# A change to a kernel

A Trainium2 kernel in raw Bass. Each change is traced through the code before it is run; then its result is given, and at the end why.

## The inputs

From the reference program:

~~~python
D_MODEL = 1024
BATCH = 1
SEQ = 256
DEPTH = 2
N_MEM = 256
DN_HEADS = 4
DN_DK = 128
DN_DV = 128
DN_CONV = 4
DN_CHUNK = 64
SWA_HEADS = 8
SWA_KV_HEADS = 2
SWA_DH = 64
WINDOW = 128
XA_HEADS = 4
XA_DH = 128
D_FF = 2816
N_BRANCH = 3
BRANCH_W = 512
DEEPNORM_ALPHA = (2 * DEPTH) ** 0.25
DEEPNORM_BETA = (8 * DEPTH) ** -0.25
LN_EPS = 1e-5
RMS_EPS = 1e-6
NEG_INF = -1e30
IN_SPLITS = (DN_HEADS * DN_DK, DN_HEADS * DN_DK, DN_HEADS * DN_DV, DN_HEADS, DN_HEADS,
             DN_HEADS * DN_DV, SWA_HEADS * SWA_DH, SWA_KV_HEADS * SWA_DH, SWA_KV_HEADS * SWA_DH,
             XA_HEADS * XA_DH, N_BRANCH * D_MODEL)
D_IN = sum(IN_SPLITS)
VALUE_SEGMENTS = (2, 8)
GROUP_WIDTH = D_MODEL // 4
N_GROUPS = 5
MIX_WIDTH = N_GROUPS * GROUP_WIDTH
POOL_WINDOWS = (2, 4, 8, 16)
POOL_CH = GROUP_WIDTH // len(POOL_WINDOWS)
CONV_WIDTH = 31
SHORT_CONV_WIDTH = 3
DIFF_HEADS = 4
DIFF_HEAD_DIM = GROUP_WIDTH // (2 * DIFF_HEADS)
MEM_HEADS = 4
Q_BLOCK = 128
PEER_HEADS = 8
def setup_inputs(seed=0):
    out = dict(first_inputs(seed))
    for name, value in second_inputs(seed + 1).items():
        if name != "x":
            out[name + "_2"] = value
    return out
def setup_inputs(seed=0):
    import zlib
    import numpy as np
    out = dict(_drawn_inputs(seed))
    spreads = {}
    factors = {'mem': 4.434,
     'mem_ln_g': 8.0,
     'mem_ln_b': 8.0,
     'dn_a_log': 2.8,
     'dn_norm_w': 8.0,
     'swa_sinks': 8.0,
     'w_mem_kv': 3.291,
     'conv_ln_g_2': 5.393,
     'conv_ln_b_2': 5.619,
     'diff_qk_norm_2': 5.92,
     'diff_subln_2': 6.026,
     'mem_norm_2': 4.252,
     'mem_qk_norm_2': 4.002,
     'group_norm_2': 2.775,
     'norm_ffn_2': 7.8}
    for name, (base, spread) in spreads.items():
        noise = np.random.default_rng([zlib.crc32(name.encode()), seed]).standard_normal(out[name].shape)
        drawn = base * np.exp(spread * noise) if base else spread * noise
        out[name] = __import__('jax').numpy.asarray(drawn.astype(out[name].dtype))
    for name, factor in factors.items():
        out[name] = (out[name] * factor).astype(out[name].dtype)
    return out
~~~

## The kernel

This version passes the check below. Parts that the changes do not touch are left out, as marked.

~~~python
import math
from contextlib import ExitStack
import numpy as np
import concourse.bass as bass
from concourse import mybir
F32 = mybir.dt.float32
U32 = mybir.dt.uint32
ALU = mybir.AluOpType
ACT = mybir.ActivationFunctionType
AX = mybir.AxisListType
P = 128
D = 1024
KC = D // P
T = 256
TT = T // P
# ... lines 16 to 78 left out
    def __init__(self, sem, per_layer, before=0):
        self.sem, self.per_layer, self.before = sem, per_layer, before
    def at(self, layer, n):
        return layer * self.per_layer + (self.before + n)
class Steps:
    def __init__(self, eng, sem):
        self.eng, self.sem, self.n = eng, sem, 0
    def did(self, instruction):
        instruction.then_inc(self.sem, 1)
        self.n += 1
    def join(self):
        self.eng.wait_ge(self.sem, self.n)
def signals_of(nc, stack, prefix=""):
    def sem(name):
        return stack.enter_context(nc.semaphore(prefix + name))
    def sig(name, per_layer, before=0):
        return Signal(sem(name), per_layer, before)
    def in_turn(name, *counts):
        one, at, all_ = sem(name), 0, sum(counts)
        parts = []
        for n in counts:
            parts.append(Signal(one, all_, at))
            at += n
        return parts
    return sem, sig, in_turn
def first_block(nc, stack, bank, x_tok, x_in, x_rows, stream, wba, params, mem_rows, mem_ln, ln_rows, consts):
    sem, sig, in_turn = signals_of(nc, stack)
    with ExitStack() as ctx:
# ... lines 107 to 116 left out
        prm_all = sb("prm", DEPTH, PRM_COLS)
# ... lines 118 to 159 left out
        sm = sb("sm", 8, 16)
# ... lines 161 to 299 left out
        def tensor(pe, during_last):
# ... lines 301 to 487 left out
            for l in range(DEPTH):
# ... lines 489 to 517 left out
                def project(w):
                    weights = slab(l, WIN_AT + w)
                    out = bank[STREAM_BANK[w]]
                    if w < BANKS:
                        pe.wait_ge(mem_evac.sem, mem_evac.at(l, 4))
                    else:
                        pe.wait_ge(stream_free[STREAM_BANK[w]].sem, stream_free[STREAM_BANK[w]].at(l, STREAM_USE[w]))
                    if w != 12:
                        two_tiles(out, weights, x).then_inc(slab_done.sem, 1)
                        return
                    for k in range(KC):
                        mm(out[:, 0:T], weights[:, k, :], x[:, k, :], start=(k == 0), stop=(k == KC - 1))
                    for tt in range(TT):
                        for k in range(KC):
                            last = mm(out[:, T + tt * P:T + tt * P + P], x[:, k, tt * P:tt * P + P],
                                      weights[:, KC + k, :], start=(k == 0), stop=(k == KC - 1))
                    last.then_inc(slab_done.sem, 1)
# ... lines 535 to 807 left out
        def scalar(act, step, during_last):
# ... lines 809 to 812 left out
            def root(l, n, tt):
                act.wait_ge(ln_var.sem, ln_var.at(l, 2 * n + tt + 1))
                fn(sd[:, tt, 0:1], mv[:, tt, 1:2], ACT.Sqrt, bias=eps[:, 0:1]).then_inc(ln_std.sem, 1)
# ... lines 816 to 820 left out
            def by_channel(l, n, tt, dst, gain, shift):
                act.wait_ge(zT_done.sem, zT_done.at(l, 2 * n + tt + 1))
                for c in range(KC // 2, KC):
                    last = fn(dst[:, c, tt * P:tt * P + P], bank[LN_BANK + 1][:, (c % 4) * P:(c % 4) * P + P], ACT.Identity,
                              bias=shift[:, c:c + 1], scale=gain[:, c:c + 1])
# ... lines 826 to 831 left out
            def ffn_by_seven(l, f, at):
                for j in range(GU_SLABS):
                    act.wait_ge(gu_done.sem, gu_done.at(l, f * FC + j + 1))
                    fn(outputs_of((l, f), j)[:, 7, :], bank[W_X[j % BANKS]][:, 0:P], ACT.Copy).then_inc(p1_copied.sem, 1)
# ... lines 836 to 850 left out
                fn(product_sums((l, f))[0], bank[W_ACC[1]][:, :], ACT.Copy).then_inc(p1_copied.sem, 1)
                root_table()
            def keys_of(s, b):
                fn(kmem[:, 2 * s:2 * s + 2, :].rearrange("p h t -> p (h t)"), bank[b][:, :],
                   ACT.Copy).then_inc(mem_evac.sem, 1)
# ... lines 856 to 859 left out
            for l in range(DEPTH):
                prm = prm_all[:, l]
# ... lines 862 to 874 left out
                for mt in range(TT):
                    fn(vmem[:, mt, :], bank[V_BANKS[l][mt]][:, :], ACT.Copy).then_inc(mem_evac.sem, 1)
# ... lines 877 to 884 left out
                fn(tiny[:, 2, :], tiny[:, 2, :], ACT.Exp, scale=-1.0).then_inc(a_exp.sem, 1)
# ... lines 886 to 889 left out
                def projected(w):
                    act.wait_ge(slab_done.sem, slab_done.at(l, WIN_AT + w + 1))
                    return bank[STREAM_BANK[w]]
# ... lines 893 to 912 left out
                fn(egl[:, :, :], gsm[:, :, 2 * HEADS:4 * HEADS], ACT.Exp).then_inc(g_exps.sem, 1)
                for tt in range(TT):
                    act.wait_ge(dec_diff.sem, dec_diff.at(l, tt + 1))
                    fn(qdec[:, tt].rearrange("p h c -> p (h c)"), bank[3 + tt][:, :],
                       ACT.Exp).then_inc(qdec_exp.sem, 1)
                for tt in range(TT):
                    act.wait_ge(dec_diff.sem, dec_diff.at(l, tt + 1))
                    fn(dec[:, tt], dec[:, tt], ACT.Exp).then_inc(dec_exp.sem, 1)
# ... lines 921 to 923 left out
                for i in range(4):
                    act.wait_ge(l2_done.sem, l2_done.at(l, i + 1))
                    fn(sq[:, 2 * i:2 * i + 2, :].rearrange("p c t -> p (c t)"), bank[3 + i][:, :], ACT.Sqrt,
                       bias=eps[:, 1:2]).then_inc(l2_std.sem, 1)
# ... lines 928 to 945 left out
                def copy_left(lev):
                    for tt in range(TT):
                        act.wait_ge(lq_done.sem, lq_done.at(l, 2 * lev + tt + 1))
                        fn(Q[:, tt].rearrange("p h c -> p (h c)"), bank[3 + tt][:, :],
                           ACT.Copy).then_inc(lq_copied.sem, 1)
                def xa_exps(h):
                    act.wait_ge(xa_max.sem, xa_max.at(l, h + 1))
                    for qt in range(TT):
                        n = 2 * h + qt
                        fn(prob[:, n * T:n * T + T], bank[ATT[h % 2]][:, qt * T:qt * T + T], ACT.Exp,
                           bias=sm[:, 1, n:n + 1], scale=P ** -0.5,
                           accum_out=sm[:, 2, n:n + 1]).then_inc(xa_exp.sem, 1)
                def xa_copy(h):
                    act.wait_ge(xa_t.sem, xa_t.at(l, h + 1))
                    fn(probT[:, 4 * h:4 * h + 4, :].rearrange("p b q -> p (b q)"), bank[ATT[h % 2]][:, :],
                       ACT.Copy).then_inc(xa_tc.sem, 1)
                def xa_branch(pair):
                    act.wait_ge(xa_o.sem, xa_o.at(l, pair + 1))
                    fn(o_xa[:, 2 * pair:2 * pair + 2, :].rearrange("p h t -> p (h t)"), bank[ATT[pair]][:, :],
                       ACT.Copy).then_inc(xa_br.sem, 1)
                def copy_o(tt):
                    act.wait_ge(o_done.sem, o_done.at(l, tt + 1))
                    fn(o_dn[:, :, tt * P:tt * P + P], bank[5][:, :].rearrange("p (h c) -> p h c", h=HEADS),
                       ACT.Copy).then_inc(o_copied.sem, 1)
                def sw_copy(grp):
                    act.wait_ge(sw_t.sem, sw_t.at(l, grp + 1))
                    fn(probT[:, 4 * grp:4 * grp + 4, :].rearrange("p b q -> p (b q)"), bank[ATT[grp % 2]][:, :],
                       ACT.Copy).then_inc(sw_tc.sem, 1)
                def sw_branch(pair):
                    act.wait_ge(sw_o.sem, sw_o.at(l, pair + 1))
                    fn(o_sw[:, 2 * pair:2 * pair + 2, :].rearrange("p h t -> p (h t)"), bank[ATT[pair]][:, :],
                       ACT.Copy).then_inc(sw_br.sem, 1)
# ... lines 978 to 1003 left out
                for tt in range(TT):
                    act.wait_ge(uw_done.sem, uw_done.at(l, tt + 1))
                    fn(u_sb[:, tt].rearrange("p h c -> p (h c)"), bank[3 + tt][:, :],
                       ACT.Copy).then_inc(u_copied.sem, 1)
# ... lines 1008 to 1018 left out
                for h in range(SW_HEADS):
                    for qt in range(TT):
# ... lines 1021 to 1023 left out
                        fn(part, part, ACT.Exp, bias=sm[:, 1, n:n + 1],
                           accum_out=sm[:, 2, n:n + 1]).then_inc(sw_exp.sem, 1)
                fn(sm[:, 5, :], sm[:, 4, :], ACT.Exp).then_inc(sw_exp.sem, 1)
                gate_raw(21)
                for i in range(2):
                    act.wait_ge(o_ms.sem, o_ms.at(l, i + 1))
                    fn(Y[:, i].rearrange("p h c -> p (h c)"), bank[3 + i][:, :], ACT.Sqrt,
                       bias=eps[:, 1:2]).then_inc(o_std.sem, 1)
# ... lines 1032 to 1063 left out
        def vector(dve, step, during_last):
# ... lines 1065 to 1105 left out
            def weight_sums(l, f, at, i):
# ... lines 1107 to 1122 left out
                v.tensor_tensor(t4, b21, t2, ALU.subtract).then_inc(t_ready.sem, 1)
            def x_sums(l, f):
# ... lines 1125 to 1134 left out
                v.tensor_tensor(s3, a11, a21, ALU.subtract).then_inc(xs_ready.sem, 1)
                v.tensor_tensor(s1, a21, a22, ALU.add).then_inc(xs_ready.sem, 1)
                dve.wait_ge(xs_ready.sem, xs_ready.at(l, 4 * f + 2))
                v.tensor_tensor(s2, s1, a11, ALU.subtract).then_inc(xs_ready.sem, 1)
                dve.wait_ge(xs_ready.sem, xs_ready.at(l, 4 * f + 3))
                v.tensor_tensor(s4, a12, s2, ALU.subtract).then_inc(xs_ready.sem, 1)
            def one_pair_sums(l, f, w):
# ... lines 1142 to 1152 left out
                v.tensor_tensor(s4, a12, s2, ALU.subtract).then_inc(hs_ready.sem, 1)
            def pair_sums(l, f, g):
# ... lines 1155 to 1165 left out
                v.tensor_tensor(s4, a12, s2, ALU.subtract).then_inc(hs_ready.sem, 1)
# ... lines 1167 to 1309 left out
            for l in range(DEPTH):
                prm = prm_all[:, l]
# ... lines 1312 to 1372 left out
                v.tensor_tensor(tiny[:, 7, :].rearrange("p (t n) -> p t n", t=TT), gsm[:, :, HEADS:2 * HEADS],
                                gsm[:, :, 0:HEADS], ALU.subtract).then_inc(gsm_copied.sem, 1)
# ... lines 1375 to 1432 left out
                for tt in range(TT):
                    step.did(v.tensor_tensor(Y[:, tt], heads("ident"), lt[:, tt], ALU.subtract))
                    dve.wait_ge(lq_done.sem, lq_done.at(l, tt + 1))
                    v.tensor_tensor(X[:, tt], heads("ident"), bank[3 + tt][:, :].rearrange("p (h c) -> p h c", h=HEADS),
                                    ALU.subtract).then_inc(xy_ready.sem, 1)
# ... lines 1438 to 1472 left out
                v.tensor_tensor(p8, p8, sm[:, 3, 0:8].unsqueeze(2).broadcast_to([P, 8, T]), ALU.mult).then_inc(xa_p.sem, 1)
# ... lines 1474 to 1523 left out
                for qt in range(TT):
                    step.did(v.tensor_reduce(sm[:, 0, SW_HEADS * qt:SW_HEADS * qt + SW_HEADS], parts[qt], AX.X, ALU.max))
                step.join()
                sink = prm[:, SINKS:SINKS + SW_HEADS].unsqueeze(1).broadcast_to([P, TT, SW_HEADS])
                def tiles(r):
                    return sm[:, r, :].rearrange("p (q h) -> p q h", q=TT)
                step.did(v.tensor_tensor(tiles(0), tiles(0), sink, ALU.max))
                step.join()
                step.did(v.tensor_scalar(sm[:, 1, :], sm[:, 0, :], -1.0, None, ALU.mult))
                step.join()
                v.tensor_tensor(tiles(4), sink, tiles(0), ALU.subtract).then_inc(sw_max.sem, 1)
                dve.wait_ge(sw_exp.sem, sw_exp.at(l, 17))
                step.did(v.tensor_tensor(sm[:, 6, :], sm[:, 2, :], sm[:, 5, :], ALU.add))
                step.join()
                step.did(v.reciprocal(sm[:, 7, :], sm[:, 6, :]))
                step.join()
                for qt in range(TT):
                    r = sm[:, 7, SW_HEADS * qt:SW_HEADS * qt + SW_HEADS].unsqueeze(2).broadcast_to(
# ... lines 1542 to 1546 left out
                step.did(v.reciprocal(flatY, flatY))
                step.join()
                step.did(v.scalar_tensor_tensor(flat_o, flat_o, prm[:, NORM_W:NORM_W + 1], flatY, ALU.mult, ALU.mult))
# ... lines 1550 to 1570 left out
        def gpsimd(pool, step):
            g = nc.gpsimd
            for l in range(DEPTH):
                for n in range(3):
                    pool.wait_ge(gb_loaded.sem, gb_loaded.at(l, 16 * (n + 1)))
                    for tt in range(1 if n == 1 else TT):
# ... lines 1577 to 1579 left out
                        part = slice(HALF if final else 0, D)
# ... lines 1581 to 1586 left out
GT = GROUP // P
N_GROUPS = 5
EPS2 = 1e-6
POOL_EDGE = 8
TAPS = 31
FIRST_TAPS = 16
S_TAPS = 3
DF_HEADS, DF_DH = 4, 32
MA_HEADS, MA_DH = 4, 64
PEER_HEADS, KEYS, TOPK = 8, 128, 16
EXPERTS = KEYS * KEYS
# ... lines 1598 to 1604 stand in the diff
OUT_ORDER = (G_POOL, G_DIFF, G_MEM, G_SHORT, G_CONV)
OUT_BANK = ((0, 1), (5, 6))
MIX_USES = 12
S_OUT = 12
OUT2_BLOCKS = N_GROUPS * GT * KC
OUT2_SLABS = OUT2_BLOCKS // BLOCKS
LAST_OUT = OUT2_SLABS - 1
S_WQ = S_OUT + LAST_OUT - 1
SLABS2 = S_WQ + HELD_FROM
# ... lines 1614 to 1639 left out
POOL_RCOUNT = ALIBI + DF_HEADS * TT * T
# ... lines 1641 to 1654 left out
M_POOLW, M_PW = _cols(GT * P), _cols(GT * GT * P)
M_COLS = _AT
def second_block(nc, stack, bank, x_tok, stream, params, mem_rows, consts, keys, ffn_rows, peer_uv, out, rows_by_dve, rows_by_pool,
                 first_ident):
    sem, sig, in_turn = signals_of(nc, stack, "b_")
    with ExitStack() as ctx:
# ... lines 1661 to 1663 left out
        edged = GT * (POOL_EDGE + T + POOL_EDGE)
# ... lines 1665 to 1670 left out
        pooled = sb("pooled", GT, T)
        sm = sb("sm2", 8, 16)
        lam = sb("lam", 8)
# ... lines 1674 to 1691 left out
        prm = sb("prm2", M_COLS)
# ... lines 1693 to 1700 left out
        ds = arena[:, 0:16 * T].rearrange("p (n k) -> p n k", k=T)
# ... lines 1702 to 1705 left out
        sh, sbg, csq, cv = (arena[:, n * T:(n + GT) * T].rearrange("p (a t) -> p a t", t=T) for n in (58, 60, 62, 64))
# ... lines 1707 to 1716 left out
        pp = sb("pp", GT, POOL_EDGE + T + POOL_EDGE)
# ... lines 1718 to 1725 left out
        flat_pp = pp[:, :, :].rearrange("p a t -> p (a t)")
        held = {4: (in_blocks(memh[:, :, :].rearrange("p c t -> p (c t)")),),
                5: (in_blocks(spare[:, 0:4 * P]), in_blocks(spare[:, 4 * P:8 * P]),
                    in_blocks(pooled[:, :, :].rearrange("p a t -> p (a t)")), in_blocks(flat_pp[:, 0:4 * P])),
# ... lines 1730 to 1751 left out
        prm_loaded = sig("prm_loaded", 16)
# ... lines 1753 to 1767 left out
        t_done = sig("t_done", 4)
        xn_dve = sig("xn_dve", 4)
        xn_act = sig("xn_act", 4)
        q0_done = sig("q0_done", 2)
        q0_copied = sig("q0_copied", 1)
        memg_ready = sig("memg_ready", 1)
        stream_free = [sig(f"stream_free{b}", len(range(b, MIX_USES, MIX_BANKS))) for b in range(MIX_BANKS)]
        qk_sq = sig("qk_sq", 4)
        qk_ms = sig("qk_ms", 4)
# ... lines 1777 to 1783 stand in the diff
        do_std = sig("do_std", 1)
        do_ready = sig("do_ready", 1)
        short_ready = sig("short_ready", 1)
        ma_done, mt_done, mo_done = in_turn("ma_by_pe", 4, 4, 1)
        ma_max, ma_ready = in_turn("ma_by_dve", 4, 1)
        ma_exp, mt_copied = in_turn("ma_by_act", 8, 4)
        lam_sums = sig("lam_sums", 1)
        lam_exp = sig("lam_exp", 1)
        pool_ready = sig("pool_ready", 1)
        poolw_done, cmean_done, cvar_done, pw_done = in_turn("conv_by_pe", 1, 1, 1, 1)
        conv_ready, ccentered = in_turn("conv_by_dve", 1, 1)
        csq_ready, cstd = in_turn("conv_by_act", 1, 1)
# ... lines 1796 to 1825 left out
        def early_loads(sp, i):
# ... lines 1827 to 1829 left out
            elif i == 1:
                sp.dma_start(prm[:, :], params[0]).then_inc(prm_loaded.sem, 16)
# ... lines 1832 to 1835 left out
        def sync(sp):
# ... lines 1837 to 1841 left out
            for n in range(RING2, DEPTH * SLABS2 - (HELD_FROM - LAST_HELD_FROM)):
# ... lines 1843 to 1851 left out
                if u == S_OUT:
                    sp.wait_ge(ds_biased.sem, ds_biased.at(l, 2 * DF_HEADS))
# ... lines 1854 to 1857 left out
                if u == S_OUT + 3:
                    sp.wait_ge(pool_ready.sem, pool_ready.at(l, 1))
                    sp.wait_ge(poolw_done.sem, poolw_done.at(l, 1))
# ... lines 1861 to 1886 left out
        def tensor(pe):
# ... lines 1888 to 1925 left out
            for l in range(DEPTH):
                def project(u):
                    if u >= MIX_BANKS:
                        pe.wait_ge(stream_free[u % MIX_BANKS].sem, stream_free[u % MIX_BANKS].at(l, u // MIX_BANKS))
                    if u == S_DV:
                        project_values(l, u, xn)
                        return
                    src = memg if u == S_MEMK else xn
                    two_tiles(bank[u % MIX_BANKS], slab(l, u), src).then_inc(slab_done.sem, 1)
# ... lines 1935 to 1944 left out
                if l == 0:
                    pe.wait_ge(memg_ready.sem, memg_ready.at(l, 1))
                    project(S_MEMK)
# ... lines 1948 to 1980 left out
                def diff_scores(first):
                    j = first // DF_HEADS
                    if j == 0:
                        pe.wait_ge(qk_std.sem, qk_std.at(l, 3))
                    for qt in range(TT):
                        for h in range(DF_HEADS):
                            if j > 0 and qt == 0:
                                pe.wait_ge(ds_biased.sem, ds_biased.at(l, h + 1))
                            rows = slice(DF_DH * h, DF_DH * h + DF_DH)
# ... lines 1990 to 2000 left out
                project(S_GATE)
                head_squares(1, "mean32", 3)
                head_squares(2, "mean32", 4)
                head_squares(0, "mean64", 5)
                project(S_CONV)
                pe.wait_ge(qk_ready.sem, qk_ready.at(l, 2))
                diff_scores(0)
                project(S_UM)
                diff_scores(4)
# ... lines 2010 to 2028 stand in the diff
                        for h in (2 * i, 2 * i + 1):
                            if qt == 0:
                                pe.wait_ge(dt_copied.sem, dt_copied.at(l, h + 1))
                            rows = slice(MA_DH * (h % 2), MA_DH * (h % 2) + MA_DH)
                            last = mm(bank[3 + h][:, qt * T:qt * T + T], qk[rows, 2, i * T + qt * P:i * T + qt * P + P],
# ... lines 2034 to 2039 stand in the diff
                            for kt in range(TT):
                                for h in (2 * i, 2 * i + 1):
                                    half = slice(64 * (h % 2), 64 * (h % 2) + 64)
                                    last = mm(dst[half, i * T + qt * P:i * T + qt * P + P],
                                              values[:, kt * GROUP + 64 * h:kt * GROUP + 64 * h + 64],
                                              pT[:, 4 * h + 2 * qt + kt, :], start=(kt == 0), stop=(kt == TT - 1))
                    return last
                pe.wait_ge(cat_sq.sem, cat_sq.at(l, 1))
                outputs(bank[2], dv, dT).then_inc(do_done.sem, 1)
                group_squares(0)
                project(S_BG)
# ... lines 2051 to 2059 left out
                project(S_CG)
# ... lines 2061 to 2095 left out
                for i in range(GT):
                    for k in range(GT):
                        at = M_PW + (GT * i + k) * P
                        last = mm(bank[2][:, i * T:i * T + T], prm[:, at:at + P], cv[:, k, :],
# ... lines 2100 to 2209 left out
        def mem_scalar(act, step, j):
            fn = nc.scalar.activation
            if j == MEM2_AT:
# ... lines 2213 to 2220 left out
                for tt in range(TT):
                    fn(ss[:, tt, 2:3], ss[:, tt, 1:2], ACT.Exp, scale=-0.5).then_inc(mem_std, 1)
            tt = j - MEM2_T_AT
            if 0 <= tt < TT:
                act.wait_ge(mem_t, tt + 1)
                fn(memh[:, 4:8, tt * P:tt * P + P], bank[4][:, :].rearrange("p (c t) -> p c t", c=4), ACT.Copy).then_inc(mem_copied, 1)
            if j == MEM2_T_AT + 3:
                act.wait_ge(mem_copied, 2 * TT)
                act.wait_ge(prm_loaded.sem, prm_loaded.at(0, 16))
                memory_gain(act, range(KC))
        def memory_gain(act, chunks):
            for c in chunks:
                last = nc.scalar.activation(memg[:, c, :], memh[:, c, :], ACT.Copy, scale=prm[:, M_MEM + c:M_MEM + c + 1])
            if c == KC - 1:
                last.then_inc(memg_ready.sem, 1)
        def scalar(act, step):
            fn = nc.scalar.activation
            def sums(l, n, tt):
# ... lines 2239 to 2245 left out
                step.did(fn(tok[:, tt, :], x_tok[:, tt, :], ACT.Square, accum_out=ss[:, tt, 0:1]))
                step.join()
                fn(ss[:, tt, 1:2], ss[:, tt, 0:1], ACT.Sqrt, bias=eps[:, 0:1], scale=1.0 / D).then_inc(rms_std.sem, 1)
# ... lines 2249 to 2251 left out
            def over_root(l, tt):
                act.wait_ge(r_ready.sem, r_ready.at(l, tt + 1))
                fn(tok[:, tt, HALF:D], x_tok[:, tt, HALF:D], ACT.Copy, scale=ss[:, tt, 2:3]).then_inc(xz_act.sem, 1)
            def by_channel(l, n, tt):
# ... lines 2256 to 2258 left out
                for c in range(4, KC):
                    last = fn(xn[:, c, tt * P:tt * P + P], bank[b][:, (c - 4) * P:(c - 4) * P + P], ACT.Copy,
                              scale=prm[:, gain + c:gain + c + 1])
                last.then_inc(xn_act.sem, 1)
            for l in range(DEPTH):
# ... lines 2264 to 2268 left out
                act.wait_ge(prm_loaded.sem, prm_loaded.at(l, 16))
                def projected(u, l=l):
                    act.wait_ge(slab_done.sem, slab_done.at(l, u + 1))
                    return bank[u % MIX_BANKS]
                def read(instruction, u):
                    instruction.then_inc(stream_free[u % MIX_BANKS].sem, 1)
                def inverse_root(dst, src, signal):
                    step.did(fn(dst, src, ACT.Ln, bias=eps[:, 0:1]))
                    step.join()
                    fn(dst, dst, ACT.Exp, scale=-0.5).then_inc(signal.sem, 1)
                def head_roots(*heads):
                    for n, i, b in heads:
                        act.wait_ge(qk_ms.sem, qk_ms.at(l, n + 1))
                        step.did(fn(sq[:, 2 * i:2 * i + 2, :].rearrange("p c t -> p (c t)"), bank[b][:, :], ACT.Ln, bias=eps[:, 0:1]))
                    step.join()
                    for n, i, b in heads:
                        root = sq[:, 2 * i:2 * i + 2, :].rearrange("p c t -> p (c t)")
                        fn(root, root, ACT.Exp, scale=-0.5).then_inc(qk_std.sem, 1)
# ... lines 2287 to 2292 left out
                def group_logs(*numbers):
                    for n in numbers:
                        act.wait_ge(cat_ms.sem, cat_ms.at(l, n + 1))
                        step.did(fn(group_root(OUT_ORDER[n]), bank[GROUP_BANK[OUT_ORDER[n]]][:, 0:T], ACT.Ln, bias=eps[:, 0:1]))
                def group_exps(*numbers):
                    for n in numbers:
                        root = group_root(OUT_ORDER[n])
                        fn(root, root, ACT.Exp, scale=-0.5).then_inc(cat_std.sem, 1)
                def heads_with_squares(u, i, dst, l=l):
                    src = projected(u, l)
                    fn(sq[:, 2 * i:2 * i + 2, :].rearrange("p c t -> p (c t)"), src[:, :], ACT.Square).then_inc(qk_sq.sem, 1)
                    read(fn(qk[:, dst, :], src[:, :], ACT.Copy), u)
                def values(u, dst, l=l):
                    read(fn(dst, projected(u, l)[:, :], ACT.Copy), u)
                if l == 0:
                    heads_with_squares(S_MEMK, 0, 3)
                    by_channel(l, 0, 0)
                    values(S_MEMV, mv)
                by_channel(l, 0, 1)
                heads_with_squares(S_DQ, 1, 0)
# ... lines 2313 to 2335 stand in the diff
                    fn(cat[:, i, :], bank[2][:, i * T:i * T + T], ACT.Copy, scale=scale)
                    last = fn(group_sq(G_POOL)[:, i * T:i * T + T], bank[2][:, i * T:i * T + T], ACT.Square, scale=scale)
                last.then_inc(cat_sq.sem, 1)
                for h in range(MA_HEADS):
                    act.wait_ge(ma_max.sem, ma_max.at(l, h + 1))
                    for qt in range(TT):
                        n = 2 * h + qt
                        fn(pm[:, n, :], bank[3 + h][:, qt * T:qt * T + T], ACT.Exp, bias=sm[:, 6, n:n + 1],
                           scale=MA_DH ** -0.5, accum_out=sm[:, 7, n:n + 1]).then_inc(ma_exp.sem, 1)
                act.wait_ge(do_done.sem, do_done.at(l, 1))
                fn(sq[:, 0:2, :].rearrange("p c t -> p (c t)"), bank[2][:, :], ACT.Square).then_inc(do_sq.sem, 1)
                fn(cat[:, 4:6, :].rearrange("p c t -> p (c t)"), bank[2][:, :], ACT.Copy).then_inc(do_copied.sem, 1)
                group_inverse(0)
                read(fn(sbg[:, :, :].rearrange("p a t -> p (a t)"), projected(S_BG)[:, :], ACT.Copy), S_BG)
# ... lines 2350 to 2355 left out
                for h in range(MA_HEADS):
                    act.wait_ge(mt_done.sem, mt_done.at(l, h + 1))
                    fn(mT[:, 4 * h:4 * h + 4, :].rearrange("p b q -> p (b q)"), bank[3 + h][:, :],
                       ACT.Copy).then_inc(mt_copied.sem, 1)
                act.dma_start(gffn, ffn_rows[l]).then_inc(gffn_loaded.sem, 16)
                act.wait_ge(cvar_done.sem, cvar_done.at(l, 1))
                step.did(fn(std[:, :], bank[2][:, 0:T], ACT.Ln, bias=eps[:, 0:1]))
                group_logs(1)
                step.join()
                fn(std[:, :], std[:, :], ACT.Exp, scale=-0.5).then_inc(cstd.sem, 1)
                group_exps(1)
                for i in range(GT):
                    act.wait_ge(cscaled.sem, cscaled.at(l, i + 1))
                    fn(cv[:, i, :], cv[:, i, :], ACT.Silu, bias=prm[:, M_CB + i:M_CB + i + 1]).then_inc(csilu.sem, 1)
                act.wait_ge(mo_done.sem, mo_done.at(l, 1))
                fn(cat[:, 8:10, :].rearrange("p c t -> p (c t)"), bank[3][:, :], ACT.Copy)
# ... lines 2372 to 2375 left out
                fn(cat[:, 2:4, :].rearrange("p c t -> p (c t)"), bank[2][:, :], ACT.Copy)
                group_square(G_CONV, bank[2][:, :])
                for n in (2, 3, 4):
                    act.wait_ge(cat_ms.sem, cat_ms.at(l, n + 1))
                    fn(group_root(OUT_ORDER[n]), bank[GROUP_BANK[OUT_ORDER[n]]][:, 0:T], ACT.Sqrt,
                       bias=eps[:, 0:1]).then_inc(cat_std.sem, 1)
                act.dma_start(subk, keys[l]).then_inc(keys_loaded.sem, 16)
                def query0(tt):
                    act.wait_ge(q0_done.sem, q0_done.at(l, tt + 1))
                    return fn(qall[:, 0, :, tt * P:tt * P + P], bank[0][:, :].rearrange("p (j t) -> p j t", j=2)[:, :, tt * P:tt * P + P],
                              ACT.Copy)
                def query(h):
# ... lines 2388 to 2391 left out
                    fn(qall[:, h].rearrange("p j t -> p (j t)"), bank[h % BANKS][:, :], ACT.Copy).then_inc(wq_copied.sem, 1)
                def softmax_exp(h, tt):
                    act.wait_ge(best_ready.sem, best_ready.at(l, h * TT + tt + 1))
                    fn(gate[:, h % 2, tt, :], best[:, tt, :], ACT.Exp, bias=gsum[:, h % 2, tt, 0:1],
                       accum_out=gsum[:, h % 2, tt, 1:2]).then_inc(gate_exp.sem, 1)
# ... lines 2397 to 2404 left out
                for n in range(GATHERS):
# ... lines 2406 to 2416 left out
                    if n == PER_HEAD and l < DEPTH - 1:
                        act.dma_start(prm[:, :], params[l + 1]).then_inc(prm_loaded.sem, 16)
                    if l < DEPTH - 1:
                        if n == GAIN_AT:
                            act.wait_ge(prm_loaded.sem, prm_loaded.at(l + 1, 16))
# ... lines 2422 to 2452 left out
        def vector(dve, step):
            v = nc.vector
            stt = v.scalar_tensor_tensor
            def over_root(l, n, tt):
                dve.wait_ge(rms_std.sem, rms_std.at(l, 2 * n + tt + 1))
                v.reciprocal(ss[:, tt, 2:3], ss[:, tt, 1:2]).then_inc(r_ready.sem, 1)
# ... lines 2459 to 2461 left out
                else:
                    stt(tok[:, tt, :], x_tok[:, tt, :], ss[:, tt, 2:3], gffn, ALU.mult, ALU.mult).then_inc(tok_ready.sem, 1)
            def by_channel(l, n, tt):
# ... lines 2465 to 2467 left out
                for c in range(4):
                    last = v.tensor_scalar(xn[:, c, tt * P:tt * P + P], bank[b][:, c * P:c * P + P],
                                           prm[:, gain + c:gain + c + 1], None, ALU.mult)
# ... lines 2471 to 2476 left out
            for l in range(DEPTH):
# ... lines 2478 to 2480 left out
                dve.wait_ge(prm_loaded.sem, prm_loaded.at(l, 16))
# ... lines 2482 to 2484 left out
                for i in range(2):
                    at = M_LP + 2 * i * DF_DH
                    last = v.tensor_tensor_reduce(junk[:, i * DF_DH:(i + 1) * DF_DH], prm[:, at:at + DF_DH], prm[:, at + DF_DH:at + 2 * DF_DH],
                                                  1.0, 0.0, ALU.mult, ALU.add, lam[:, i:i + 1])
                last.then_inc(lam_sums.sem, 1)
                v_sub = v.tensor_tensor(lam[:, 5:6], prm[:, M_SUB:M_SUB + 1], prm[:, M_1LAM:M_1LAM + 1], ALU.mult)
                step.did(v_sub)
                def over_head_root(n, i, dst, gain):
                    dve.wait_ge(qk_std.sem, qk_std.at(l, n + 1))
                    r = sq[:, 2 * i:2 * i + 2, :].rearrange("p c t -> p (c t)")
                    stt(qk[:, dst, :], qk[:, dst, :], prm[:, gain:gain + 1], r, ALU.mult, ALU.mult).then_inc(qk_ready.sem, 1)
# ... lines 2496 to 2502 left out
                def convolve(dst, src, taps, w, part):
                    for k in part:
                        for i in range(GT):
                            col = prm[:, w + taps * i + k:w + taps * i + k + 1]
                            if k == 0:
                                step.did(v.tensor_scalar(dst[:, i, :], src[:, i, 0:T], col, None, ALU.mult))
                            else:
                                dve.wait_ge(step.sem, step.n - 1)
                                last = stt(dst[:, i, :], src[:, i, k:k + T], col, dst[:, i, :], ALU.mult, ALU.add)
                                if k < part[-1] or i < GT - 1:
                                    step.did(last)
                    return last
                def biased(n):
                    h = n % DF_HEADS
                    dve.wait_ge(ds_done.sem, ds_done.at(l, n + 1))
                    for qt in range(TT):
                        at = ALIBI + (h * TT + qt) * T
                        last = v.tensor_tensor_reduce(ds[:, 2 * n + qt, :], bank[3 + n % 4][:, qt * T:qt * T + T], cst[:, at:at + T],
                                                      DF_DH ** -0.5, -3.0e38, ALU.add, ALU.max, sm[:, 0, 2 * n + qt:2 * n + qt + 1])
                    last.then_inc(ds_biased.sem, 1)
# ... lines 2523 to 2552 stand in the diff
                                             AX.X, ALU.max))
# ... lines 2554 to 2560 stand in the diff
                step.join()
                v.tensor_tensor(pm, pm, sm[:, 5, 8:16].unsqueeze(2).broadcast_to([P, 8, T]), ALU.mult).then_inc(ma_ready.sem, 1)
                def group_scaled(n):
                    g = OUT_ORDER[n]
                    dve.wait_ge(cat_std.sem, cat_std.at(l, n + 1))
                    if n > 1:
                        step.did(v.reciprocal(group_root(g), group_root(g)))
                        step.join()
                    for c in (GT * g, GT * g + 1):
                        last = stt(cat[:, c, :], cat[:, c, :], prm[:, M_GROUP + c:M_GROUP + c + 1], group_root(g), ALU.mult,
# ... lines 2571 to 2575 left out
                stt(cat[:, 4:6, :], cat[:, 4:6, :], lam[:, 5:6], sq[:, 2:4, :], ALU.mult, ALU.mult).then_inc(do_ready.sem, 1)
                dve.wait_ge(cmean_done.sem, cmean_done.at(l, 1))
                dve.wait_ge(conv_ready.sem, conv_ready.at(l, 1))
                v.tensor_tensor(cv[:, :, :], cv[:, :, :], bank[2][:, 0:T].unsqueeze(1).broadcast_to([P, GT, T]),
                                ALU.subtract).then_inc(ccentered.sem, 1)
                dve.wait_ge(slab_done.sem, slab_done.at(l, S_CG + 1))
                dve.wait_ge(stream_free[S_H % MIX_BANKS].sem, stream_free[S_H % MIX_BANKS].at(l, S_H // MIX_BANKS + 1))
                v.tensor_tensor(spad[:, :, S_TAPS // 2:S_TAPS // 2 + T], bank[S_CG % MIX_BANKS][:, :].rearrange("p (a t) -> p a t", a=GT),
                                sh[:, :, :], ALU.mult).then_inc(stream_free[S_CG % MIX_BANKS].sem, 1)
# ... lines 2585 to 2590 left out
                for i in range(GT):
                    stt(cv[:, i, :], cv[:, i, :], prm[:, M_CG + i:M_CG + i + 1], std[:, :], ALU.mult,
# ... lines 2593 to 2628 left out
                def sums_first8(h, tt):
                    step.join()
                    step.did(v.tensor_tensor(cand[:, :, :], top[:, 0, :].unsqueeze(2).broadcast_to([P, TOPK, TOPK]),
                                             top[:, 1, :].unsqueeze(1).broadcast_to([P, TOPK, TOPK]), ALU.add))
# ... lines 2633 to 2657 left out
                def numbers(h, tt):
# ... lines 2659 to 2661 left out
                    stt(idx[:, h % 2, tt, :], pick[:, 0, :], float(KEYS), pick[:, 1, :], ALU.mult, ALU.add).then_inc(idx_ready.sem, 1)
                def places_of_half(part):
# ... lines 2664 to 2679 left out
                    stt(idx[:, 0, 0, some], pick[:, 0, some], float(KEYS), pick[:, 1, some], ALU.mult, ALU.add).then_inc(idx_ready.sem, 1)
# ... lines 2681 to 2768 left out
                if l < DEPTH - 1:
                    dve.wait_ge(prm_loaded.sem, prm_loaded.at(l + 1, 16))
                    by_channel(l + 1, 0, 0)
                sums_of_rows(1)
        def gpsimd(pool, step):
# ... lines 2774 to 2776 left out
            for l in range(DEPTH):
                W = POOL_EDGE + T + POOL_EDGE
                src = stream_free[S_POOL % MIX_BANKS]
                pool.wait_ge(src.sem, src.at(l, S_POOL // MIX_BANKS + 1))
# ... lines 2781 to 2794 left out
                g.tensor_tensor(pooled[:, :, :], pooled[:, :, :], pp[:, :, POOL_EDGE:POOL_EDGE + T], ALU.subtract).then_inc(pool_ready.sem, 1)
# ... lines 2796 to 2838 left out
        for at, name in ((FFN1_AT[l], "ffn1"), (FFN2_AT[l], "ffn2")):
# ... lines 2840 to 2903 left out
        at = {S_POOL: 0, S_CONV: 256, S_GATE: 512, S_DQ: 768, S_DK: 1024, S_H: 1536, S_BG: 1792, S_CG: 2048, S_UM: 2304}
# ... lines 2905 to 2920 left out
        for at, name in ((M_NORM, "norm_mix_2"), (M_MEM, "mem_norm_2"), (M_FFN, "norm_ffn_2"), (M_PSCALE, "pool_scale_2"),
                         (M_CG, "conv_ln_g_2"), (M_CB, "conv_ln_b_2"), (M_GROUP, "group_norm_2")):
            cols = by_partition(a[name][l])
            o[:, at:at + cols.shape[1]] = cols
        for at, name, taps in ((M_DW, "conv_dw_2", TAPS), (M_SW, "sconv_w_2", S_TAPS)):
            o[:, at:at + GT * taps] = np.asarray(a[name][l]).reshape(taps, GT, P).transpose(2, 1, 0).reshape(P, GT * taps)
        for at, g in ((M_DQ, a["diff_qk_norm_2"][l][0]), (M_DK, a["diff_qk_norm_2"][l][1]), (M_SUB, a["diff_subln_2"][l]),
                      (M_MQ, a["mem_qk_norm_2"][l][0]), (M_MK, a["mem_qk_norm_2"][l][1])):
# ... lines 2929 to 2947 left out
        half = [np.minimum(t + w // 2, T) - np.maximum(t - w // 2, 0) for w in (2 << (2 * i), 4 << (2 * i))]
# ... lines 2949 to 2962 left out
        bank = [ctx.enter_context(nc.psum_tensor(f"bank{i}", [P, 512], F32)) for i in range(8)]
# ... lines 2964 to 3006 left out
~~~

## The check

Each version is built for the chip and then run in the instruction-level simulator with its race detector on. The run must end, and the outputs must be finite and agree with the reference within bounds. A version can fail by a data race, a semaphore race, a deadlock, NaN or inf, wrong values, a read of memory that it has not written, or a refusal by the build. The simulator fills memory that was never written with NaN and refuses most reads of bytes that still belong to an earlier tile.

## Change 1, to the kernel above

~~~diff
--- before.py
+++ after.py
@@ -1598,7 +1598,6 @@
 S_MEMK, S_MEMV, S_DQ, S_DK, S_GATE, S_CONV, S_UM, S_POOL, S_DV, S_H, S_BG, S_CG = range(12)
 MIX_BANKS = 2
 G_POOL, G_CONV, G_DIFF, G_SHORT, G_MEM = range(5)
-POOL_COPY_AT = 3
 HELD_FROM = 5
 LAST_HELD_FROM = 4
 REZERO_AT = 192
@@ -1777,7 +1776,8 @@
         qk_std = sig("qk_std", 4)
         qk_ready = sig("qk_ready", 4)
         ds_done, dt_done, do_done, do_ms = in_turn("diff_by_pe", 8, 4, 1, 1)
-        ds_biased, ds_max, da_ready = in_turn("diff_by_dve", 8, 1, 1)
+        ds_biased = sig("ds_biased", 8)
+        ds_max, da_ready = in_turn("diff_by_dve", 2, 1)
         ds_exp, dt_copied = in_turn("diff_by_act", 16, 4)
         do_copied = sig("do_copied", 1)
         do_sq = sig("do_sq", 1)
@@ -2010,19 +2010,13 @@
                 head_squares(3, "mean64", 7)
                 project(S_POOL)
                 project(S_DV)
-                project(S_H)
                 pe.wait_ge(da_ready.sem, da_ready.at(l, 1))
                 for h in range(DF_HEADS):
                     for b in range(4):
                         qt, kt = b // 2, b % 2
                         last = tr(bank[3 + h][:, b * P:b * P + P], ds[:, 2 * h + qt, kt * P:kt * P + P], c_("ident"))
                     last.then_inc(dt_done.sem, 1)
-                pe.wait_ge(prm_loaded.sem, prm_loaded.at(l, 16))
-                pe.wait_ge(pool_ready.sem, pool_ready.at(l, 1))
-                for i in range(GT):
-                    last = mm(bank[2][:, i * T:i * T + T], prm[:, M_POOLW + i * P:M_POOLW + i * P + P], pooled[:, i, :],
-                              start=True, stop=True)
-                last.then_inc(poolw_done.sem, 1)
+                project(S_H)
                 pe.wait_ge(qk_ready.sem, qk_ready.at(l, 4))
                 for i in range(GT):
                     for qt in range(TT):
@@ -2034,6 +2028,12 @@
                                       qk[rows, 3, i * T:i * T + T], start=True, stop=True)
                             if qt == TT - 1:
                                 last.then_inc(ma_done.sem, 1)
+                pe.wait_ge(prm_loaded.sem, prm_loaded.at(l, 16))
+                pe.wait_ge(pool_ready.sem, pool_ready.at(l, 1))
+                for i in range(GT):
+                    last = mm(bank[2][:, i * T:i * T + T], prm[:, M_POOLW + i * P:M_POOLW + i * P + P], pooled[:, i, :],
+                              start=True, stop=True)
+                last.then_inc(poolw_done.sem, 1)
                 def outputs(dst, values, pT):
                     for i in range(GT):
                         for qt in range(TT):
@@ -2313,23 +2313,25 @@
                 heads_with_squares(S_DK, 2, 1)
                 head_roots((0, 1, 3), (1, 2, 4), (2, 0, 5))
                 read(fn(sg[:, :], projected(S_GATE)[:, :], ACT.Sigmoid), S_GATE)
-                heads_with_squares(S_UM, 3, 2)
                 act.wait_ge(lam_sums.sem, lam_sums.at(l, 1))
                 fn(lam[:, 2:4], lam[:, 0:2], ACT.Exp).then_inc(lam_exp.sem, 1)
-                act.wait_ge(ds_max.sem, ds_max.at(l, 1))
-                for n in range(16):
-                    fn(ds[:, n, :], ds[:, n, :], ACT.Exp, bias=sm[:, 1, n:n + 1],
-                       accum_out=sm[:, 2, n:n + 1]).then_inc(ds_exp.sem, 1)
-                    if n == POOL_COPY_AT:
-                        read(fn(pp[:, :, POOL_EDGE:POOL_EDGE + T], projected(S_POOL)[:, :].rearrange("p (a t) -> p a t", a=GT),
-                                ACT.Copy), S_POOL)
+                def diff_exps(j):
+                    act.wait_ge(ds_max.sem, ds_max.at(l, j + 1))
+                    for n in range(8 * j, 8 * j + 8):
+                        fn(ds[:, n, :], ds[:, n, :], ACT.Exp, bias=sm[:, 1, n:n + 1],
+                           accum_out=sm[:, 2, n:n + 1]).then_inc(ds_exp.sem, 1)
+                diff_exps(0)
+                heads_with_squares(S_UM, 3, 2)
+                diff_exps(1)
+                read(fn(pp[:, :, POOL_EDGE:POOL_EDGE + T], projected(S_POOL)[:, :].rearrange("p (a t) -> p a t", a=GT),
+                        ACT.Copy), S_POOL)
                 head_roots((3, 3, 7))
                 values(S_DV, dv)
-                read(fn(sh[:, :, :].rearrange("p a t -> p (a t)"), projected(S_H)[:, :], ACT.Copy), S_H)
                 for h in range(DF_HEADS):
                     act.wait_ge(dt_done.sem, dt_done.at(l, h + 1))
                     fn(dT[:, 4 * h:4 * h + 4, :].rearrange("p b q -> p (b q)"), bank[3 + h][:, :],
                        ACT.Copy).then_inc(dt_copied.sem, 1)
+                read(fn(sh[:, :, :].rearrange("p a t -> p (a t)"), projected(S_H)[:, :], ACT.Copy), S_H)
                 act.wait_ge(poolw_done.sem, poolw_done.at(l, 1))
                 for i in range(GT):
                     scale = prm[:, M_PSCALE + i:M_PSCALE + i + 1]
@@ -2523,30 +2525,36 @@
                 def conv_part(first, end):
                     step.did(convolve(cv, cpad, TAPS, M_DW, range(first, end)))
                 dve.wait_ge(in_loaded, 16 * (l + 1))
+                def negative_max(j):
+                    half = slice(DF_HEADS * TT * j, DF_HEADS * TT * (j + 1))
+                    dve.wait_ge(ds_biased.sem, ds_biased.at(l, DF_HEADS * (j + 1)))
+                    v.tensor_scalar(sm[:, 1, half], sm[:, 0, half], -1.0, None, ALU.mult).then_inc(ds_max.sem, 1)
                 for n in range(DF_HEADS):
                     biased(n)
+                negative_max(0)
                 dve.wait_ge(stream_free[S_CONV % MIX_BANKS].sem, stream_free[S_CONV % MIX_BANKS].at(l, S_CONV // MIX_BANKS + 1))
                 conv_part(0, 8)
                 for n in range(DF_HEADS, 2 * DF_HEADS):
                     biased(n)
-                dve.wait_ge(ds_biased.sem, ds_biased.at(l, 8))
-                v.tensor_scalar(sm[:, 1, :], sm[:, 0, :], -1.0, None, ALU.mult).then_inc(ds_max.sem, 1)
-                conv_part(8, 18)
-                dve.wait_ge(ds_exp.sem, ds_exp.at(l, 16))
+                negative_max(1)
                 dve.wait_ge(lam_exp.sem, lam_exp.at(l, 1))
                 step.did(stt(lam[:, 4:5], lam[:, 2:3], prm[:, M_LAM:M_LAM + 1], lam[:, 3:4], ALU.add, ALU.subtract))
-                step.did(v.reciprocal(sm[:, 3, :], sm[:, 2, :]))
-                step.join()
-                step.did(v.tensor_scalar(sm[:, 4, 0:8], sm[:, 3, 8:16], lam[:, 4:5], None, ALU.mult))
-                step.join()
-                step.did(v.tensor_tensor(ds[:, 8:16, :], ds[:, 8:16, :], sm[:, 4, 0:8].unsqueeze(2).broadcast_to([P, 8, T]), ALU.mult))
+                dve.wait_ge(ds_exp.sem, ds_exp.at(l, 8))
+                step.did(v.reciprocal(sm[:, 3, 0:8], sm[:, 2, 0:8]))
+                step.join()
+                step.did(v.tensor_tensor(ds[:, 0:8, :], ds[:, 0:8, :], sm[:, 3, 0:8].unsqueeze(2).broadcast_to([P, 8, T]), ALU.mult))
+                conv_part(8, 10)
+                dve.wait_ge(ds_exp.sem, ds_exp.at(l, 16))
+                step.did(v.reciprocal(sm[:, 3, 8:16], sm[:, 2, 8:16]))
+                step.join()
+                step.did(v.tensor_scalar(sm[:, 4, 0:8], sm[:, 3, 8:16], lam[:, 4:5], -1.0, ALU.mult, ALU.mult))
                 step.join()
                 for n in range(8):
-                    last = stt(ds[:, n, :], ds[:, n, :], sm[:, 3, n:n + 1], ds[:, 8 + n, :], ALU.mult, ALU.subtract)
+                    last = stt(ds[:, n, :], ds[:, 8 + n, :], sm[:, 4, n:n + 1], ds[:, n, :], ALU.mult, ALU.add)
                 last.then_inc(da_ready.sem, 1)
                 over_head_root(2, 0, 3, M_MK)
                 over_head_root(3, 3, 2, M_MQ)
-                conv_part(18, 23)
+                conv_part(10, 24)
                 for h in range(MA_HEADS):
                     dve.wait_ge(ma_done.sem, ma_done.at(l, h + 1))
                     step.did(v.tensor_reduce(sm[:, 5, 2 * h:2 * h + 2], bank[3 + h][:, :].rearrange("p (q k) -> p q k", q=TT),
@@ -2554,7 +2562,7 @@
                     step.join()
                     v.tensor_scalar(sm[:, 6, 2 * h:2 * h + 2], sm[:, 5, 2 * h:2 * h + 2], -MA_DH ** -0.5, None,
                                     ALU.mult).then_inc(ma_max.sem, 1)
-                conv_part(23, 28)
+                conv_part(24, 28)
                 dve.wait_ge(ma_exp.sem, ma_exp.at(l, 8))
                 step.did(v.reciprocal(sm[:, 5, 8:16], sm[:, 7, 0:8]))
                 convolve(cv, cpad, TAPS, M_DW, range(28, TAPS)).then_inc(conv_ready.sem, 1)
~~~

### Trace

1. Hunks in order.
- Constants: `POOL_COPY_AT` goes.
- Semaphores: `ds_biased` gets its own semaphore (8 per layer); `ds_max, da_ready` share one (2, 1).
- PE: `project(S_H)` (bank 1) moves behind the `ds` transposes (banks 3 to 6). The pool matmuls (bank 2) and their two waits move behind the memory scores.
- ACT: the 16 exps on `ds`, `sm` rows 1 and 2 split into `diff_exps(0)` and `diff_exps(1)`. The S_UM read sits between them, the S_POOL copy follows them, and the S_H copy follows the `dT` copies.
- DVE: `negative_max` runs per half. Half 0 of `ds` is normalised early, the combination is rewritten with a negated factor, and conv parts become 8-10, 10-24, 24-28.

2. Semaphore arithmetic. DVE issues `biased` 0..3 (`ds_biased` 8l+1 to 8l+4), then `negative_max(0)` (`ds_max` 3l+1). Next come `biased` 4..7 (8l+5 to 8l+8), `negative_max(1)` (3l+2) and `da_ready` (3l+3). `da_ready.at(l,1)` is 3l+2+1, which agrees. For l=0 the values are 1, 2, 3; for l=1 they are 4, 5, 6. Could a wait be met by another increment? Every increment of each semaphore comes from DVE in this order, and the waits name exact counts. The old shared layout could not hold this interleaving, and the split handles it. PE's `ds_biased.at(l, h + 1)` and sync's `ds_biased.at(l, 2 * DF_HEADS)` use the same object, so they follow the new numbering.

3. `negative_max(0)`: `half` is columns 0:8, written by `sm[:, 0, 2*n+qt]` for n=0..3. The wait `ds_biased.at(l, DF_HEADS * (j + 1))` is 8l+4. VectorE is strict FIFO, and the increment sits on the last instruction of head 3. For j=1 the half is 8:16 and the wait is 8l+8. Both halves are covered by their own wait, so the same-engine read hazard, where the Trainium skill says DRAIN gives no safety, is closed by a semaphore.

4. ACT exps. `diff_exps(0)` waits 3l+1, covers n=0..7 and brings `ds_exp` to 8. `diff_exps(1)` waits 3l+2, covers n=8..15 and brings it to 16. `ds_exp` still precedes `dt_copied` on the shared "diff_by_act", since the `dT` copies come after both. While ACT works on n=8..15, DVE touches only `ds[:, 0:8, :]` and `sm` columns 0:8 after `ds_exp.at(l, 8)`. Meanwhile `biased` 4..7 writes `ds` 8..15 and `sm[:,0,8:16]` beside ACT's first half. These are disjoint bytes.

5. DVE arithmetic. `lam[:,4:5]` needs `lam_exp`; ACT issues it before `diff_exps(0)`, and DVE waits for it. `reciprocal(sm[:, 3, 0:8])`, join, multiply: ds0 becomes p0/r0. Later `sm[:,4,n]` = (1/r1)·lam·(-1), and the final `stt` gives ds1·sm4 + ds0. Before it was ds0/r0 - ds1·lam/r1, which is the same value. Index n pairs `ds[8+n]` with `sm[:,3,8+n]`, for n=0, 4 and 7 alike. A pointer scalar with an immediate is allowed; the immediate is fp32. Is `ds[:, 0:8]` complete before the final `stt`? Two joins stand after its `step.did`, so yes. The `lam[:,4:5]` write is covered by the first join.

6. Convolution. Taps 0-8, 8-10, 10-24, 24-28, 28-31 cover 0..30 once. In `conv_part(8,10)`, (k=8,i=0) waits `step.n - 1`, leaving only the `ds` multiply open. (8,1) leaves (8,0) open, which is another row. (9,0) leaves (8,1) open, while (8,0) is done; (9,1) leaves (9,0) open. The next part starts after joins. `conv_part(24,28)` follows the head loop's joins, and the tail part starts with only the reciprocal of `sm[:,5,8:16]` open. No stale accumulate remains.

7. PE banks and stream reads. S_UM (6, bank 0) waits three uses. S_POOL (7, bank 1) waits MEMV, DK, CONV. S_DV (8, bank 0) waits MEMK, DQ, GATE, UM, so four. S_H (9, bank 1) waits four with POOL as fourth. Slab order 6, 7, 8, 9 is unchanged, so `slab_done.at(l, u+1)` still matches. ACT reads bank 0 for UM, then DV; bank 1 for POOL, then H. Each is the order the counts assume.

8. Deadlock, followed in full. `diff_exps(0)` needs DVE `biased` 0..3, which need `diff_scores(0)`. ACT then reads UM, projected right after. PE `diff_scores(4)` needs only `ds_biased` 1..4. `head_squares(3)` needs the UM square, which follows exps 0. `project(S_DV)` needs the UM read. `da_ready` needs exps 1, which need `biased` 4..7, and none of these need S_POOL or S_DV. ACT then handles POOL, `head_roots((3, 3, 7))` and DV, all already issued by PE before its `da_ready` wait. Transposes lead to `dT` copies, then S_H is projected and copied. The memory scores need `dt_copied` and `qk_ready` 4, and the latter needs `qk_std` 4, which ACT gave earlier. Pool matmuls need `pool_ready`, which hangs on the POOL copy. ACT waits `poolw_done` only after the S_H copy. There is no cycle. The gpsimd wait on S_POOL's read is unchanged.

9. Does the moved pool matmul lose protection? Its waits `prm_loaded` and `pool_ready` moved with it. Bank 2's next writer waits `cat_sq.at(l, 1)`, after ACT read both halves. `poolw_done` still leads "conv_by_pe". Sync's load at `S_OUT + 3` waits both `pool_ready` and `poolw_done`, so `pooled` and `pp` are not overwritten early. That load comes later, but the S_H to S_CG slabs precede it in sync's order, so PE is not starved of them.

10. Memory scores write banks 3+h without the pool wait. Their guard is `dt_copied.at(l, h + 1)` per bank, still present. The transposes into banks 3..6 follow `da_ready`, hence all `biased` reads.

11. Sync's S_OUT load waits `ds_biased` 8, still meaning that all eight `biased` have finished. What its destination aliases is in left-out lines. The new `sh` write comes later than before and is read behind the S_H count of 5.

12. One more semaphore is allocated. The core has 256, of which some are reserved, and the total cannot be formed from the printed lines. Other uses of `POOL_COPY_AT` are not visible.

13. Weighing: no fault found. The riskiest new access is DVE scaling `ds[:, 0:8, :]` while ACT exponentiates the other half; `dve.wait_ge(ds_exp.sem, ds_exp.at(l, 8))` closes it. The residue is the semaphore budget and unseen aliases. The forecast is that the version passes.

Verdict before the run: it passes the check (chance of passing: 85 in 100).

### Result

The version passed the check. It also gave the right result on a Trainium2 chip.

## Why change 1 passed

A near version failed with a data race:

~~~text
RaceCondition: Single-core race (core 0)
READ(sm2) without proper synchronization with prior op WRITE(sm2) which is DVE instruction #1800, but this READ is only synchronized with DVE instructions through #1799.
[cut]
~~~

From that version to this one:

~~~diff
--- before.py
+++ after.py
@@ -1777,5 +1777,6 @@
         qk_ready = sig("qk_ready", 4)
         ds_done, dt_done, do_done, do_ms = in_turn("diff_by_pe", 8, 4, 1, 1)
-        ds_biased, ds_max, da_ready = in_turn("diff_by_dve", 8, 2, 1)
+        ds_biased = sig("ds_biased", 8)
+        ds_max, da_ready = in_turn("diff_by_dve", 2, 1)
         ds_exp, dt_copied = in_turn("diff_by_act", 16, 4)
         do_copied = sig("do_copied", 1)
~~~

The easiest place to break was the count behind `negative_max(1)`. The change makes DVE increment in the order four `biased`, one `ds_max`, four `biased`, one `ds_max`, one `da_ready`.

`in_turn` numbers its parts as blocks, so `in_turn("diff_by_dve", 8, 2, 1)` expects all eight `ds_biased` increments first. In the near version, within a layer, `negative_max(0)` gave increment 5 and `biased` 4 to 7 gave 6 to 9. The wait `ds_biased.at(l, 8)` for 8 was then met after `biased(6)`. The `tensor_scalar` behind it reads `sm[:, 0, 8:16]`, while `biased(7)` writes columns 14 and 15.

The message fits: a READ of `sm2` synchronized through DVE #1799 and not with WRITE #1800. Likely #1800 is the first `tensor_tensor_reduce` of `biased(7)`; the message does not name the read.

`ds_biased = sig("ds_biased", 8)` keeps 8 for the eighth `biased`. In the remaining pair, `ds_max` 1 and 2 come before `da_ready` 3, which is also issue order.

The rule that parts sharing a semaphore must be incremented in block order comes from the code of `in_turn` and `at`. That program order on VectorE does not protect such a read comes from the Trainium skill's VectorE page.

The trace in hindsight. Step 2 decided it: it counted `ds_max` at 3l+1 and 3l+2, `da_ready` at 3l+3, and noted that the shared layout could not hold the interleaving. Step 3 tied each half of `sm` to its own wait. It did not work out which read the shared count would release early.

Step 4 is false in "DVE touches only `ds[:, 0:8, :]` and `sm` columns 0:8": `conv_part(8, 10)` also runs there and writes `cv`. The disjointness from ACT's half of `ds` and `sm` still holds.

Steps 11 and 12 left the aliases of the S_OUT load, the semaphore total and other uses of `POOL_COPY_AT` to left-out lines. The passing build and run settle the last two, and show no race from the first.

To carry over. When a change interleaves increments of signals that share one semaphore through `in_turn`, write out the issue order and compare each `at` value with the increment that really reaches it, same-engine waits included.
